# A change to a kernel

A Trainium2 kernel in Tile for eight cores. Each change is traced through the code before it is run; then its result is given, and at the end why.

## The inputs

From the reference program:

~~~python
D_MODEL = 1024
BATCH = 1
SEQ = 1024
DEPTH = 1
DEC_BATCH = 1
DEC_SEQ = 256
PAST_LEN = 128
GRID_W = 64
CHUNK = 128
A_GROUPS = 4
A_WIDTH = 512
A_GC = A_WIDTH // A_GROUPS
POOL_WINDOWS = (2, 4, 8, 16)
B_WIDTH = 512
B_GC = B_WIDTH // len(POOL_WINDOWS)
N_HEADS = 8
N_KV_HEADS = 2
HEAD_DIM = 64
C_WIDTH = N_HEADS * HEAD_DIM
KV_WIDTH = N_KV_HEADS * HEAD_DIM
Q_BLOCK = 128
ROPE_THETA = 10000.0
ROPE_PAIRS_AXIS = HEAD_DIM // 4
D_WIDTH = 512
CONV_W = 3
N_BRANCHES = 4
A_COLS = 2 * A_WIDTH
B_COLS = B_WIDTH
C_COLS = C_WIDTH + 2 * KV_WIDTH
D_COLS = 3 * D_WIDTH
G_COLS = N_BRANCHES * D_MODEL
OFF_A = 0
OFF_B = OFF_A + A_COLS
OFF_C = OFF_B + B_COLS
OFF_D = OFF_C + C_COLS
OFF_G = OFF_D + D_COLS
N_IN = OFF_G + G_COLS
N_EXPERTS = 16
D_FF_EXPERT = 1024
EC_CAPACITY = 2
ALPHA = (2 * DEPTH) ** 0.25
BETA = (8 * DEPTH) ** -0.25
LN_EPS = 1e-5
RMS_EPS = 1e-6
kernel_name = 'hybrid_bidir_encoder_two_groups'
~~~

The reference program's inputs, by name, type and shape, before any split over the cores:

~~~text
x_prompt: bfloat16 [1, 1024, 1024]
x_sample: bfloat16 [1, 256, 1024]
c_prompt: bfloat16 [1, 1024]
c_sample: bfloat16 [1, 1024]
w_ada: bfloat16 [1, 1024, 6144]
b_ada: bfloat16 [1, 6144]
w_in: bfloat16 [1, 1024, 7936]
a_ln_g: bfloat16 [1, 512]
a_ln_b: bfloat16 [1, 512]
a_ws: bfloat16 [1, 4, 128, 128]
a_bs: bfloat16 [1, 4, 128]
b_wg: bfloat16 [1, 4, 128, 128]
b_scale: bfloat16 [1, 512]
c_q_g: bfloat16 [1, 64]
c_k_g: bfloat16 [1, 64]
d_conv: bfloat16 [1, 3, 512]
p_a: bfloat16 [1, 512, 1024]
p_b: bfloat16 [1, 512, 1024]
p_c: bfloat16 [1, 512, 1024]
p_d: bfloat16 [1, 512, 1024]
w_o: bfloat16 [1, 1024, 1024]
ln1_g: bfloat16 [1, 1024]
ln1_b: bfloat16 [1, 1024]
r_w: bfloat16 [1, 1024, 16]
r_b: bfloat16 [1, 16]
e_w1: bfloat16 [1, 16, 1024, 1024]
e_w3: bfloat16 [1, 16, 1024, 1024]
e_w2: bfloat16 [1, 16, 1024, 1024]
ln2_g: bfloat16 [1, 1024]
ln2_b: bfloat16 [1, 1024]
~~~

## The kernel

This version passes the check below. Parts that the changes do not touch are left out, as marked.

~~~python
import numpy as np
from contextlib import ExitStack
import concourse.bass as bass
from concourse import mybir
from concourse.libnrt import PhysicalAddress, get_dma_mask_from_physical, logical_to_physical_core_id
F32 = mybir.dt.float32
BF = mybir.dt.bfloat16
F16 = mybir.dt.float16
AF = mybir.ActivationFunctionType
ALU = mybir.AluOpType
AX = mybir.AxisListType
GROUPS = [list(range(8))]
ALPHA = 2.0 ** 0.25
YS = 1.0 / 16
LN_EPS = 1e-5
RMS_EPS = 1e-6
OFF_C = 1536
OFF_D = 2304
OFF_G = 3840
def input_shard_spec():
    ax = ("core_a", "core_b", "hbm")
    return {
        "e_w1": (None, ax, None, None),
        "e_w3": (None, ax, None, None),
        "e_w2": (None, ax, None, None),
    }
def _core_tables():
# ... lines 28 to 32 left out
    for i in range(8):
# ... lines 34 to 39 left out
        T = np.concatenate([np.full(144, 1024), np.full(48, 256)])
# ... lines 41 to 69 left out
def _dump(nc, name, ap):
    pass
def kernel(tc, ins, outs):
    nc = tc.nc
    es = ExitStack()
    with es:
        _body(nc, tc, ins, outs, es)
def _body(nc, tc, ins, outs, es):
    V, A, G, T, SY = nc.vector, nc.scalar, nc.gpsimd, nc.tensor, nc.sync
    es.enter_context(nc.allow_non_contiguous_dma(reason="small vectors"))
# ... lines 80 to 82 left out
    d_modr = nc.dram_tensor("d_modr", [8, 2, 512], F16)
    d_kvs = nc.dram_tensor("d_kvs", [256, 704], F16)
    d_modr_in = nc.dram_tensor("d_modr_in", [2, 512], F16)
    d_kvs_in = nc.dram_tensor("d_kvs_in", [32, 704], F16)
    d_h2s_in = nc.dram_tensor("d_h2s_in", [32, 1024], F16)
    d_h2s = nc.dram_tensor("d_h2s", [256, 1024], F16)
    cst = es.enter_context(tc.tile_pool(name="cst", bufs=1))
    wx = es.enter_context(tc.tile_pool(name="wx", bufs=1))
    ps = es.enter_context(tc.psum_pool(name="ps", bufs=1))
    def bank(tag="mm", bufs=2, dt=F32, n=512):
        return ps.tile([128, n], dt, name=f"ps_{tag}", tag=tag, bufs=bufs)
    def gbank():
        return bank("gg", 2)
    cc = cst.tile([128, 792], F32, name="cc")
# ... lines 97 to 108 left out
    ident16 = cst.tile([128, 128], F16, name="ident16")
    identb = cst.tile([128, 128], BF, name="identb")
    onesb = cst.tile([128, 128], BF, name="onesb")
    V.memset(onesb[:], 1.0)
    onesf = cst.tile([128, 128], F32, name="onesf")
    V.memset(onesf[:], 1.0)
    epsr = cst.tile([128, 1], F32, name="epsr")
    V.memset(epsr[:], RMS_EPS)
    epsl = cst.tile([128, 1], F32, name="epsl")
    V.memset(epsl[:], LN_EPS)
    epsy = cst.tile([128, 1], F32, name="epsy")
    V.memset(epsy[:], LN_EPS * YS * YS)
    def rstd_of(pool, var, n, eps):
        a = pool.tile([128, 1], F32, name="rs_a", tag="rs_a", bufs=3)
        G.tensor_scalar(out=a[:n], in0=var, scalar1=eps, scalar2=None, op0=ALU.add)
        r = pool.tile([128, 1], F32, name="rs_r", tag="rs_r", bufs=3)
        G.tensor_tensor(out=r[:n], in0=a[:n], in1=negh[:n], op=ALU.pow)
        return r
    def ln_stats(pool, src, n, width):
        st = pool.tile([128, 2, 6], F32, name="bn_st", tag="bn_st", bufs=3)
        nch = width // 512
        for c in range(nch):
            V.bn_stats(out=st[:n, c, :], in_=src[:, c * 512 : (c + 1) * 512])
        mv = pool.tile([128, 2], F32, name="bn_mv", tag="bn_mv", bufs=3)
        V.bn_aggr(out=mv[:n], in_=st[:n, 0:nch, :])
        return mv, rstd_of(pool, mv[:n, 1:2], n, LN_EPS)
# ... lines 135 to 140 left out
    NRING = 9
# ... lines 142 to 149 left out
    def issue(n):
        w = wx.tile([128, 8, 512], BF, name=f"w_{n}", tag="wst", bufs=NRING)
# ... lines 152 to 174 left out
    def pump(done=0, upto=None):
        state[1] += done
        while state[0] < len(order) and state[0] < state[1] + NRING and order[state[0]] != upto:
            issue(order[state[0]])
            state[0] += 1
    keep = es.enter_context(tc.tile_pool(name="keep", bufs=1))
    x1p = keep.tile([128, 1024], F32, name="x1p")
    x1s = keep.tile([128, 256], F32, name="x1s")
    rows = keep.tile([128, 3, 1024], F16, name="rows")
    rowss = keep.tile([128, 4, 256], F16, name="rowss")
    lnr = keep.tile([128, 2, 1024], BF, name="lnr")
    lnh = keep.tile([128, 2, 512], BF, name="lnh")
    lnrs = keep.tile([128, 4, 256], BF, name="lnrs")
    xsq = keep.tile([128, 256], BF, name="xsq")
    h2b = keep.tile([128, 1024], F16, name="h2b")
    h2sb = keep.tile([128, 256], F16, name="h2sb")
    af4 = keep.tile([128, 8, 4], F32, name="af4")
    rwf = keep.tile([128, 8, 16], F32, name="rwf")
    rws = keep.tile([128, 2, 8, 32], F32, name="rws")
    rc1 = keep.tile([128, 2, 16], F32, name="rc1")
    rc0 = keep.tile([128, 2, 16], F32, name="rc0")
    aff = keep.tile([128, 8, 2, 2], F32, name="aff")
    es1 = ExitStack()
    ph = es1.enter_context(tc.tile_pool(name="ph1", bufs=1))
    sched = ExitStack()
    sched.enter_context(tc.manual_schedule())
    cT = ph.tile([128, 2, 8], BF, name="cT")
# ... lines 202 to 205 left out
    xp = ph.tile([128, 1024], BF, name="xp")
    SY.dma_start(out=xp[:], in_=ins["x_prompt"][0, bass.ds(pid * 128, 128), :])
    xs = ph.tile([72, 1024], BF, name="xs")
    V.memset(xs[32:64], 0.0)
    bac = ph.tile([128, 2], BF, name="bac")
# ... lines 211 to 219 left out
    ctb = ph.tile([128, 1120], F32, name="ctb", tag="ctb", bufs=1)
# ... lines 221 to 224 left out
    qg = ph.tile([128, 2], F32, name="qg")
    qgb = ph.tile([128, 2], BF, name="qgb")
# ... lines 227 to 229 left out
    th = ph.tile([128, 16], F32, name="cth")
    A.activation(out=th[:], in_=cT[:].rearrange("p s k -> p (s k)"), func=AF.Tanh, scale=0.5)
    A.preload_act_table_set("natural_log_exp_and_others")
    sc = ph.tile([128, 8, 2], F16, name="sc")
    V.scalar_tensor_tensor(out=sc[:].rearrange("p k s -> p s k"), in0=th[:].rearrange("p (s k) -> p s k", s=2), scalar=1.0, in1=cT[:], op0=ALU.add, op1=ALU.mult)
    modc = ph.tile([128, 4], F32, name="modc")
# ... lines 236 to 239 left out
    def x_stats(src, n):
        mv, rs = ln_stats(ph, src[:n], n, 1024)
        o = ph.tile([128, 1024], F16, name="xhat", tag="xhat", bufs=2)
        xh.append((o, src, n, mv, rs))
    xh = []
    V.scalar_tensor_tensor(out=modc[:].rearrange("p (j s) -> p j s", s=2), in0=pm[:, 0:4].rearrange("p (j s) -> p j s", s=2), scalar=0.5, in1=bac[:].unsqueeze(2).to_broadcast([128, 2, 2]), op0=ALU.mult, op1=ALU.add)
    kA = [ph.tile([128, 1280], F16, name=f"kA{g}") for g in range(2)]
    moda = ph.tile([128, 8, 4], F32, name="moda")
# ... lines 248 to 251 left out
        cx.wait_inc(cx.sems[0], i0, acquire=[moda[:]])
    V.tensor_copy(ident16[:], ident)
    V.tensor_copy(identb[:], ident)
    for o, src, n, mv, rs in xh:
        V.tensor_scalar(out=o[:n], in0=src[:n], scalar1=mv[:n, 0:1], scalar2=rs[:n, 0:1], op0=ALU.subtract, op1=ALU.mult)
    hT = ph.tile([128, 8, 160], F16, name="hT")
    hX = ph.tile([128, 8, 192], F16, name="hX")
# ... lines 259 to 269 left out
    modv = ph.tile([128, 2, 2, 8], F32, name="modv")
# ... lines 271 to 277 left out
    lgb = ph.tile([128, 2, 512], BF, name="lgb")
    SY.dma_start(out=lgb[:, 0, :], in_=ins["a_ln_g"][0:1, :].to_broadcast([128, 512]))
    SY.dma_start(out=lgb[:, 1, :], in_=ins["a_ln_b"][0:1, :].to_broadcast([128, 512]))
    bar = ph.tile([2, 512], BF, name="bar")
    for s in range(2):
        SY.dma_start(out=bar[s : s + 1, :], in_=ins["b_ada"][0:1, bass.ds(pid * 512 + 2048, 512)])
    wgb = ph.tile([128, 4, 128], BF, name="wgb")
    SY.dma_start(out=wgb[:], in_=ins["b_wg"][0].rearrange("g c d -> c g d"))
    bsc = ph.tile([128, 4], BF, name="bsc")
    SY.dma_start(out=bsc[:], in_=ins["b_scale"][0].rearrange("(g p) -> p g", p=128))
    cwb = ph.tile([128, 4, 3], BF, name="cwb")
    for j in range(3):
        SY.dma_start(out=cwb[:, :, j], in_=ins["d_conv"][0, j, :].rearrange("(g p) -> p g", p=128))
    wsr = ph.tile([128, 4, 128], BF, name="wsr")
    SY.dma_start(out=wsr[:], in_=ins["a_ws"][0].rearrange("g p q -> p g q"))
    wss = ph.tile([32, 4, 128], BF, name="wss")
    SY.dma_start(out=wss[:], in_=ins["a_ws"][0, :, bass.ds((pid % 4) * 32, 32), :].rearrange("g p q -> p g q"))
    bsb = ph.tile([128, 4, 160], BF, name="bsb")
# ... lines 296 to 309 left out
    _dump(nc, "hT", hT[:])
    def wform(dst, w, c0, src, n):
        for k in range(8):
            T.matmul(dst, lhsT=w[:, k, c0 : c0 + 128], rhs=src[:, k, 0:n], start=(k == 0), stop=(k == 7))
    v3 = lambda ap: ap.rearrange("p (a n) -> p a n", n=160)
    def rms_rope(pz, nt, gcol, dst, tags):
        n = nt * 160
        sq = ph.tile([128, 320], F32, name="rr_sq", tag="rr_sq", bufs=2)
        lr = ph.tile([128, 320], F32, name="rr_l", tag="rr_l", bufs=2)
# ... lines 319 to 335 left out
    kvm = ph.tile([128, 352], F16, name="kvm")
    kvs = ph.tile([32, 704], F16, name="kvs")
    V.memset(kvm[:, 224:288], 1.0)
    V.memset(kvs[:, 64:128], 1.0)
    qT = ph.tile([128, 4, 160], F16, name="qT")
# ... lines 341 to 354 left out
    def q_mm(j0):
        pq = bank("po", 2)
        for j in range(2):
            for k in range(8):
                for g in range(2):
                    hd = (g * 4 + j0 + j) * 64
                    T.matmul(pq[64 * g : 64 * g + 64, j * 160 : (j + 1) * 160], lhsT=wq[:, k, hd : hd + 64], rhs=hT[:, k, :], start=(k == 0), stop=(k == 7))
        return rms_rope(pq[:, 0:320], 2, 0, qT[:, j0 : j0 + 2, :], ("gg", 2))
# ... lines 363 to 368 left out
    kva = ph.tile([128, 8, 352], F16, name="kva")
# ... lines 370 to 373 left out
        cx.wait_inc(cx.sems[0], i0, acquire=[kva[:]])
# ... lines 375 to 379 left out
    vA = ph.tile([128, 512], F16, name="vA")
# ... lines 381 to 390 left out
    ug = ph.tile([128, 4, 160], F16, name="ug")
    vfs = []
    for (n, c0), pvv in zip(((32, 128), (128, 0)), pvvs):
        vf = ph.tile([128, 512], F32, name="vf", tag="xhat", bufs=2)
# ... lines 395 to 399 left out
    cwf = ph.tile([128, 4, 3], F32, name="cwf")
    zx = ph.tile([128, 4, 192], F32, name="zx")
    cv = ph.tile([128, 768], F32, name="cv")[:].rearrange("p (a n) -> p a n", n=192)
    yd = ph.tile([128, 4, 160], F16, name="yd")
    bscf = ph.tile([128, 4], F32, name="bscf")
    zb = ph.tile([128, 4, 192], F32, name="zb", tag="zbx", bufs=1)
    pool = ph.tile([128, 4, 192], F16, name="pooled")
    modr = ph.tile([2, 512], F16, name="modr")
    def pooling():
        s_a = ph.tile([128, 1024], F32, name="s_a", tag="rt1024", bufs=1)[:, 0:768].rearrange("p (a n) -> p a n", n=192)
        sbcd = ph.tile([128, 1280], F32, name="sbcd", tag="gtc", bufs=1)
# ... lines 411 to 426 left out
    def halo_mm(w, g0):
        pb = gbank()
        for j in range(2):
            wform(pb[:, j * 192 : (j + 1) * 192], w, (g0 + j) * 128, hX, 192)
        return pb[:, 0:384]
    vsm = ph.tile([128, 2, 192], F16, name="vsm")
    vS = ph.tile([128, 512], F16, name="vS")
    def unit_u(g0):
        pu = gbank()
        for j in range(2):
            wform(pu[:, j * 160 : (j + 1) * 160], wu, (g0 + j) * 128, hT, 160)
        A.activation(out=ug[:, g0 : g0 + 2, :].rearrange("p a n -> p (a n)"), in_=pu[:, 0:320], func=AF.Gelu_apprx_tanh)
        if g0:
            A.preload_act_table_set("exp_and_others")
            pump(1)
    def av_norm():
        for (n, c0), vf in zip(((32, 128), (128, 0)), vfs):
            mv, rs = ln_stats(ph, vf[:n], n, 512)
            V.scalar_tensor_tensor(out=vf[:n], in0=vf[:n], scalar=mv[:n, 0:1], in1=lgb[:n, 0, :], op0=ALU.subtract, op1=ALU.mult)
            dst = kvs[:, 192:704] if n == 32 else vA[:]
            V.scalar_tensor_tensor(out=dst, in0=vf[:n], scalar=rs[:n, 0:1], in1=lgb[:n, 1, :], op0=ALU.mult, op1=ALU.add)
        G.dma_start(out=d_kvs_in[:, :], in_=kvs[:])
        with tc.collective(replica_groups=GROUPS, shared_outs=[d_kvs[:, :]], sems=1) as cx:
            i1 = cx.remote_dma_broadcast_einops(d_kvs[:, :].rearrange("r c -> (r c)"), d_kvs_in[:, :].rearrange("r c -> (r c)"), remote_sem=cx.sems[0], repeat="R c -> S (R c)")
            cx.wait_inc(cx.sems[0], i1, acquire=[d_kvs[:, :]])
        G.dma_start(out=vsm[:], in_=d_kvs[:, 0:192].rearrange("(a p) c -> p a c", p=128))
        G.dma_start(out=vS[:], in_=d_kvs[bass.ds((pid // 4) * 128, 128), 192:704])
    def unit_x(g0):
        pb = halo_mm(tiles["wdx"], g0)
        A.activation(out=zx[:, g0 : g0 + 2, :].rearrange("p a n -> p (a n)"), in_=pb, func=AF.Copy)
        if g0:
            pump(1)
    def unit_c(g0):
        pb = halo_mm(tiles["wdc"], g0)
        zz_ = zx[:, g0 : g0 + 2, :].rearrange("p a n -> p (a n)")
        V.tensor_tensor(out=zz_, in0=zz_, in1=pb, op=ALU.mult)
        if g0:
            pump(1)
    def unit_conv(g0):
        if not g0:
            V.tensor_copy(cwf[:], cwb[:])
        for g in (g0, g0 + 1):
            V.tensor_scalar(out=cv[:, g, 1:191], in0=zx[:, g, 0:190], scalar1=cwf[:, g, 0:1], scalar2=None, op0=ALU.mult)
            V.scalar_tensor_tensor(out=cv[:, g, 1:191], in0=zx[:, g, 1:191], scalar=cwf[:, g, 1:2], in1=cv[:, g, 1:191], op0=ALU.mult, op1=ALU.add)
            V.scalar_tensor_tensor(out=cv[:, g, 1:191], in0=zx[:, g, 2:192], scalar=cwf[:, g, 2:3], in1=cv[:, g, 1:191], op0=ALU.mult, op1=ALU.add)
    def unit_b(g0):
        pb = gbank()
        for j in range(2):
            wform(pb[:, j * 160 : (j + 1) * 160], tiles["wdb"], (g0 + j) * 128, hT, 160)
        p3 = pb[:, 0:320].rearrange("p (a n) -> p a n", n=160)
        V.scalar_tensor_tensor(out=yd[:, g0 : g0 + 2, 0:128], in0=p3[:, :, 0:128], scalar=YS, in1=cv[:, g0 : g0 + 2, 8:136], op0=ALU.mult, op1=ALU.mult)
        V.scalar_tensor_tensor(out=yd[:, g0 : g0 + 2, 128:160], in0=p3[:, :, 128:160], scalar=YS, in1=cv[:, g0 : g0 + 2, 152:184], op0=ALU.mult, op1=ALU.mult)
        if g0:
            pump(1)
    def unit_z(g0):
        pb = halo_mm(tiles["wb"], g0)
        A.activation(out=zb[:, g0 : g0 + 2, :].rearrange("p a n -> p (a n)"), in_=pb, func=AF.Copy)
        if g0:
            V.tensor_scalar(out=bscf[:], in0=bsc[:], scalar1=YS, scalar2=None, op0=ALU.mult)
            pump(1)
    def unit_r():
        pr = gbank()
        for k in range(8):
            T.matmul(pr[0:2, :], lhsT=sc[:, k, :], rhs=tiles["war"][:, k, :], start=(k == 0), stop=(k == 7))
        V.scalar_tensor_tensor(out=modr[:], in0=pr[0:2, :], scalar=0.5, in1=bar[:], op0=ALU.mult, op1=ALU.add)
        SY.dma_start(out=d_modr_in[:, :], in_=modr[:])
        pump(1)
        with tc.collective(replica_groups=GROUPS, shared_outs=[d_modr[:, :, :]], sems=1) as cx:
            i2 = cx.remote_dma_broadcast_einops(d_modr[:, :, :].rearrange("r s c -> (r s c)"), d_modr_in[:, :].rearrange("s c -> (s c)"), remote_sem=cx.sems[0], repeat="R c -> S (R c)")
            cx.wait_inc(cx.sems[0], i2, acquire=[d_modr[:, :, :]])
    acc = ph.tile([128, 1280], F32, name="acc", tag="acc", bufs=1)[:].rearrange("p (a n) -> p a n", n=160)
    mT = ph.tile([128, 8, 160], F16, name="mT")
    yb = ph.tile([128, 4, 160], F16, name="yb")
    ya = ph.tile([128, 4, 160], F16, name="ya")
    yc = ph.tile([128, 4, 160], F16, name="yc")
    def gate_mm(bn, hf, d0):
# ... lines 503 to 506 left out
        if bn == "c":
            if not cgates:
                cgates.append(ph.tile([128, 1280], F32, name="gtc", tag="gtc", bufs=1))
            gt = cgates[0][:, (hf * 2 + d0 // 2) * 320 :][:, 0:320]
        else:
            gt = ph.tile([128, 320], F32, name="gt", tag="gt", bufs=2)[:]
        A.activation(out=gt, in_=pg[:, 0:320], func=AF.Tanh, scale=0.5)
        return gt
    def proj_mm(bn, yb_, hf, d0, gt):
# ... lines 516 to 525 left out
        else:
            pr_ = ph.tile([128, 320], F32, name="prd", tag="prd", bufs=2)
# ... lines 528 to 533 left out
    def filler():
# ... lines 535 to 555 left out
        wsT = ph.tile([128, 4, 160], BF, name="wsT")
        V.tensor_copy(wsT[:].rearrange("p g n -> p (g n)"), pt[:, 0:640])
        for g0 in (0, 2):
# ... lines 559 to 563 left out
            sv = ph.tile([128, 320], F32, name="sv", tag="prd", bufs=2)[:].rearrange("p (a n) -> p a n", n=160)
# ... lines 565 to 576 left out
    def fill(n=1):
        for _ in range(n):
            next(fl, None)
    rwb = ph.tile([128, 8, 16], BF, name="rwb")
    rbb = ph.tile([128, 16], BF, name="rbb")
    mvT = ph.tile([128, 2, 2, 8], F16, name="mvT")
    mvf = ph.tile([128, 2, 2, 8], F32, name="mvf")
# ... lines 584 to 596 left out
    def params_mod():
        for v in range(2):
            for s in range(2):
                SY.dma_start(out=mvT[:, v, s, :], in_=d_modr[2 + 2 * v : 4 + 2 * v, s, :].rearrange("a (p k) -> a p k", k=8))
        for v in range(3):
            SY.dma_start(out=rows[:, v, :].rearrange("p (a c) -> p a c", a=2), in_=d_modr[2 * v : 2 * v + 2, 0:1, :].rearrange("a s c -> s a c").to_broadcast([128, 2, 512]))
        for j in range(4):
            pj = slice(32 * j, 32 * j + 32)
            SY.dma_start(out=rowss[pj], in_=d_modr[j // 2 :: 2, 1:2, (j % 2) * 256 : (j % 2) * 256 + 256].rearrange("v s c -> s v c").to_broadcast([32, 4, 256]))
    sc2p = ph.tile([128, 1120], F32, name="sc2p", tag="ctb", bufs=1)[:, 0:1024]
    sc2s = ph.tile([128, 256], F32, name="sc2s")[:]
    def params_use():
# ... lines 609 to 614 left out
        rsum = ph.tile([128, 4, 16], F32, name="rsum")
        rsh = ph.tile([128, 2, 8, 16], F32, name="rsh", tag="prd", bufs=2)
# ... lines 617 to 626 left out
    qA = [ph.tile([128, 4, 128], F16, name=f"qA{g}") for g in range(2)]
    qS = [ph.tile([128, 4, 32], F16, name=f"qS{g}") for g in range(2)]
# ... lines 629 to 635 left out
    mx = ph.tile([128, 16], F32, name="mx")
    mxs = ph.tile([128, 2], F32, name="mxs")
# ... lines 638 to 660 left out
    m8 = ph.tile([128, 10], F32, name="m8")
# ... lines 662 to 664 left out
    mhi = ph.tile([128, 10], F16, name="mhi")
    V.tensor_copy(mhi[:], m8[:])
    mpd = ph.tile([128, 2, 128], F16, name="mpd")
# ... lines 668 to 685 left out
    yt = ph.tile([128, 2, 4, 2, 64], F16, name="yt")
    def finish_pv(po, s, nj):
        rc = ph.tile([128, 2, 4], F32, name="rc", tag="rc", bufs=2)
        for g in range(2):
            o3 = po[g][:, 0 : nj * 65].rearrange("p (j d) -> p j d", d=65)
            V.reciprocal(rc[:, g, 0:nj], o3[:, :, 64 - 64 * g])
            V.scalar_tensor_tensor(out=yt[:, s, 0:nj, g, :], in0=o3[:, :, g : 64 + g], scalar=YS, in1=rc[:, g, 0:nj].unsqueeze(2).to_broadcast([128, nj, 64]), op0=ALU.mult, op1=ALU.mult)
    zz = ph.tile([1, 260], F16, name="zz")
# ... lines 694 to 697 left out
    def pv_mm(r, g, pe):
        for j in range(4):
            T.matmul(po[g][:, j * 65 : j * 65 + 65], lhsT=pe[:, j * 128 : (j + 1) * 128], rhs=kva[:, r, 160 + 127 * g : 225 + 127 * g], start=False, stop=False)
    pl_ = pooling()
    next(pl_)
    prev = None
    for r in range(8):
        for g in range(2):
            pS = bank()
            T.matmul(pS[:], lhsT=kA[g][:, r * 128 : (r + 1) * 128], rhs=qA[g][:].rearrange("p j t -> p (j t)"), start=True, stop=True)
            pe = ph.tile([128, 512], F16, name="pexp", tag="pexp", bufs=3)
            A.activation(out=pe[:], in_=pS[:], func=AF.Exp)
# ... lines 710 to 723 left out
        if r >= 2:
            next(pl_, None)
    pv_mm(*prev)
    for g in range(2):
        T.matmul(po[g][:, 0:260], lhsT=zz[:, 0:128], rhs=zz[:], start=False, stop=True)
    finish_pv(po, 0, 4)
    fill(8)
# ... lines 731 to 733 left out
    for a in range(2):
        pS = bank()
        for g in range(2):
            T.matmul(pS[:, g * 128 : (g + 1) * 128], lhsT=kA[g][:, 1024 + a * 128 : 1152 + a * 128], rhs=qS[g][:].rearrange("p j t -> p (j t)"), start=True, stop=True)
        pe = ph.tile([128, 512], F16, name="pexp", tag="pexp", bufs=3)
        A.activation(out=pe[:, 0:256], in_=pS[:, 0:256], func=AF.Exp)
# ... lines 740 to 748 left out
    for j in range(4):
        T.transpose(pt[:, j * 128 : (j + 1) * 128], yt[:, 0, j].rearrange("p g d -> p (g d)"), ident16[:])
    T.transpose(pt[:, 512:640], yt[:, 1, 0].rearrange("p g d -> p (g d)"), ident16[:])
    V.tensor_copy(yc[:, :, 0:128], pt[:, 0:512].rearrange("p (j t) -> p j t", j=4))
    V.tensor_copy(yc[:, :, 128:160], pt[:, 512:640].rearrange("p (j t) -> p j t", j=4))
# ... lines 754 to 761 left out
    def stats_q(pool, src):
        st = pool.tile([128, 6], F32, name="qs_st", tag="qs_st", bufs=2)
        V.bn_stats(out=st[:], in_=src)
        mq = pool.tile([128, 2], F32, name="qs_mq", tag="qs_mq", bufs=2)
        V.bn_aggr(out=mq[:], in_=st[:])
        V.scalar_tensor_tensor(out=mq[:, 1:2], in0=mq[:, 0:1], scalar=mq[:, 0:1], in1=mq[:, 1:2], op0=ALU.mult, op1=ALU.add)
        pq_ = bank("tr", 2)
        T.matmul(pq_[:, 0:2], lhsT=m4, rhs=mq[:], start=True, stop=True)
        yield
        mm = pool.tile([128, 3], F32, name="qs_mm", tag="qs_mm", bufs=2)
        V.tensor_copy(mm[:, 0:2], pq_[:, 0:2])
        V.tensor_tensor(out=mm[:, 2:3], in0=mm[:, 0:1], in1=mm[:, 0:1], op=ALU.mult)
        V.tensor_tensor(out=mm[:, 2:3], in0=mm[:, 1:2], in1=mm[:, 2:3], op=ALU.subtract)
        rs = rstd_of(pool, mm[:, 2:3], 128, LN_EPS)
        yield mm[:, 0:1], rs[:, 0:1]
    stt = V.scalar_tensor_tensor
    sums = ph.tile([128, 8], F32, name="sums")
    sqj = ph.tile([128, 1024], F16, name="sqj", tag="xhat", bufs=2)
    def centred(src, c):
        mu = sums[:, c + 2 : c + 3]
        V.tensor_scalar(out=mu, in0=sums[:, c : c + 1], scalar1=sums[:, c + 1 : c + 2], scalar2=1.0 / 1024, op0=ALU.add, op1=ALU.mult)
        A.activation(out=sqj[:], in_=src, func=AF.Square, scale=-1.0, bias=mu, accum_out=sums[:, c + 3 : c + 4])
        a = ph.tile([128, 1], F32, name="rs_a", tag="rs_a", bufs=3)
        G.tensor_scalar(out=a[:], in0=sums[:, c + 3 : c + 4], scalar1=1.0 / 1024, scalar2=LN_EPS, op0=ALU.mult, op1=ALU.add)
        r = ph.tile([128, 1], F32, name="rs_r", tag="rs_r", bufs=3)
        G.tensor_tensor(out=r[:], in0=a[:], in1=negh, op=ALU.pow)
        return mu, r
    tp = ph.tile([128, 1024], F32, name="rt", tag="rt1024", bufs=1)
    tq = ph.tile([128, 256], F32, name="rt", tag="rt256", bufs=1)
    pys = []
    for hf in range(2):
        py = bank()
        for k in range(8):
            T.matmul(py[:], lhsT=mT[:, k, 0:128], rhs=wo[hf][:, k, :], start=(k == 0), stop=(k == 7))
        pys.append(py)
    pyq = gbank()
    for k in range(8):
        for j in range(4):
            T.matmul(pyq[32 * j : 32 * j + 32, 0:256], lhsT=mT[:, k, 128:160], rhs=wo[j // 2][:, k, (j % 2) * 256 : (j % 2) * 256 + 256], start=(k == 0), stop=(k == 7))
    for hf in range(2):
        hc = slice(hf * 512, (hf + 1) * 512)
        stt(out=tp[:, hc], in0=pys[hf][:], scalar=0.5 / YS, in1=rows[:, 0, hc], op0=ALU.mult, op1=ALU.mult)
        stt(out=tp[:, hc], in0=xp[:, hc], scalar=ALPHA, in1=tp[:, hc], op0=ALU.mult, op1=ALU.add, accum_out=sums[:, hf : hf + 1])
    mu1, rs = centred(tp[:], 0)
    stt(out=tq[:], in0=pyq[:, 0:256], scalar=0.5 / YS, in1=rowss[:, 0, :], op0=ALU.mult, op1=ALU.mult)
    stt(out=tq[:], in0=xsq[:], scalar=ALPHA, in1=tq[:], op0=ALU.mult, op1=ALU.add)
    tn = ph.tile([128, 1280], F32, name="tn", tag="acc", bufs=1)[:, 0:1024]
    stt(out=tn, in0=tp[:], scalar=mu1, in1=lnr[:, 0, :], op0=ALU.subtract, op1=ALU.mult)
    sq1 = stats_q(ph, tq[:])
    next(sq1)
    for hf in range(2):
        hc = slice(hf * 512, (hf + 1) * 512)
        stt(out=x1p[:, hc], in0=tn[:, hc], scalar=rs[:, 0:1], in1=lnr[:, 1, hc], op0=ALU.mult, op1=ALU.add, accum_out=sums[:, 4 + hf : 5 + hf])
    muq, rsq = next(sq1)
    mu2, rs2 = centred(x1p[:], 4)
    x1T = ph.tile([128, 1280], F32, name="x1T", tag="gtc", bufs=1)[:].rearrange("p (k n) -> p k n", k=8)
    for d in range(0, 8, 4):
# ... lines 819 to 821 left out
        if d:
            A.activation(out=x1T[:, d : d + 4, 0:128], in_=pt[:].rearrange("p (a n) -> p a n", a=4), func=AF.Copy)
        else:
            V.tensor_copy(x1T[:, d : d + 4, 0:128], pt[:].rearrange("p (a n) -> p a n", a=4))
    stt(out=tq[:], in0=tq[:], scalar=muq, in1=lnrs[:, 0, :], op0=ALU.subtract, op1=ALU.mult)
    stt(out=x1s[:], in0=tq[:], scalar=rsq, in1=lnrs[:, 1, :], op0=ALU.mult, op1=ALU.add)
    pt = gbank()
    for k in range(8):
        for j in range(4):
            pj = slice(32 * j, 32 * j + 32)
            T.matmul(pt[pj, k * 32 : k * 32 + 32], lhsT=x1s[pj, k::8], rhs=cc[pj, 32 * j : 32 * j + 32], start=True, stop=True)
    A.activation(out=x1T[:, :, 128:160], in_=pt[:, 0:256].rearrange("p (k n) -> p k n", k=8), func=AF.Copy)
    sq2 = stats_q(ph, x1s[:])
    next(sq2)
    stt(out=tp[:], in0=x1p[:], scalar=mu2, in1=sc2p, op0=ALU.subtract, op1=ALU.mult)
    muq2, rsq2 = next(sq2)
    lg = keep.tile([128, 2, 16], F32, name="lg")
    plt = bank()
# ... lines 840 to 844 left out
    lgT = ph.tile([128, 256], F32, name="lgT", tag="gt", bufs=2)
    A.activation(out=lgT[:, 0:128], in_=plt[:, 0:128], func=AF.Copy)
    A.activation(out=lgT[:, 128:256].rearrange("p (j t) -> p j t", j=4), in_=plt[:, 128:160].unsqueeze(1).to_broadcast([128, 4, 32]), func=AF.Copy)
    pl = bank()
    T.matmul(pl[:, 0:16], lhsT=lgT[:, 0:128], rhs=sel16, start=True, stop=True)
    pl2 = pl[:, 16:32]
    T.matmul(pl2, lhsT=lgT[:, 128:256], rhs=sel16, start=True, stop=True)
    for s, p_, mu_, rs_ in ((0, pl, mu2, rs2[:, 0:1]), (1, pl2, muq2, rsq2)):
        stt(out=lg[:, s, :], in0=rc1[:, s, :], scalar=mu_, in1=p_[:, 0:16], op0=ALU.mult, op1=ALU.subtract)
    for s, p_, mu_, rs_ in ((0, pl, mu2, rs2[:, 0:1]), (1, pl2, muq2, rsq2)):
        stt(out=lg[:, s, :], in0=lg[:, s, :], scalar=rs_, in1=rc0[:, s, :], op0=ALU.mult, op1=ALU.subtract)
    nm = keep.tile([128, 2], F32, name="nm")
    V.tensor_reduce(out=nm[:], in_=lg[:], axis=AX.X, op=ALU.min)
    sm = keep.tile([128, 2], F32, name="sm")
    for s in range(2):
        A.activation(out=lg[:, s, :], in_=lg[:, s, :], func=AF.Exp, scale=-1.0, bias=nm[:, s : s + 1], accum_out=sm[:, s : s + 1])
    rc_ = keep.tile([128, 2], F32, name="rcs")
    V.reciprocal(rc_[:], sm[:])
    V.tensor_tensor(out=aff[:].rearrange("p s q e -> p q s e"), in0=lg[:].rearrange("p q (s e) -> p q s e", e=2), in1=rc_[:].unsqueeze(2).unsqueeze(3).to_broadcast([128, 2, 8, 2]), op=ALU.mult)
    with tc.collective(replica_groups=GROUPS, shared_outs=[af4[:]], sems=1) as cx:
        i0 = cx.remote_dma_broadcast_einops(af4[:], aff[:].rearrange("p s q e -> p s (q e)"), remote_sem=cx.sems[0], rearrange="R p S f -> S p R f")
        cx.wait_inc(cx.sems[0], i0, acquire=[af4[:]])
    stt(out=h2b[:], in0=tp[:], scalar=rs2[:, 0:1], in1=rows[:, 1, :], op0=ALU.mult, op1=ALU.add)
    stt(out=tq[:], in0=x1s[:], scalar=muq2, in1=sc2s, op0=ALU.subtract, op1=ALU.mult)
    stt(out=h2sb[:], in0=tq[:], scalar=rsq2, in1=rowss[:, 1, :], op0=ALU.mult, op1=ALU.add)
    for j in range(4):
        SY.dma_start(out=d_h2s_in[:, j * 256 : (j + 1) * 256], in_=h2sb[32 * j : 32 * j + 32, :])
# ... lines 872 to 875 left out
    m = es.enter_context(tc.tile_pool(name="moe", bufs=1, reuse_waits="tile"))
    h2a = m.tile([128, 8, 1024], F16, name="h2a", tag="big", bufs=1)
    h2sa = m.tile([128, 2, 1024], F16, name="h2sa", tag="hs", bufs=1)
# ... lines 879 to 881 left out
        cx.wait_inc(cx.sems[1], i1, acquire=[h2a[:]])
        cx.wait_inc(cx.sems[2], i2, acquire=[d_h2s[:, :]])
    x1h = m.tile([128, 2, 512], F32, name="x1h")
# ... lines 885 to 892 left out
    afs = m.tile([128, 2, 2], F32, name="afs")
    for b in range(4):
        V.tensor_copy(afs[32 * b : 32 * b + 32], af4[32 * b : 32 * b + 32, b::4, 2:4])
    afr = m.tile([128, 2, 1280], F32, name="afr")
    pump(2)
    selT = m.tile([128, 2, 1024], F16, name="selT")
    selTs = m.tile([128, 2, 256], F16, name="selTs")
    sel = m.tile([128, 8, 2, 128], F16, name="sel")
    sels = m.tile([128, 2, 2, 128], F16, name="sels")
    def cmp(out, row, col, op):
        V.tensor_scalar(out=out, in0=row, scalar1=col, scalar2=None, op0=op)
    def rows_p(e, hf):
        pa = gbank()
        for i in range(4):
            r = hf * 4 + i
            T.matmul(pa[:, i * 128 : (i + 1) * 128], lhsT=af4[:, r, e : e + 1].to_broadcast([128, 128]), rhs=ident, start=True, stop=True)
        A.activation(out=afr[:, e, hf * 512 : (hf + 1) * 512], in_=pa[:], func=AF.Copy)
    def rows_s(e):
        pa = gbank()
        for r in range(8):
            T.matmul(pa[:, r * 32 : (r + 1) * 32], lhsT=af4[0:32, r, 2 + e : 3 + e].to_broadcast([32, 128]), rhs=ident[0:32, 0:32], start=True, stop=True)
        A.activation(out=afr[:, e, 1024:1280], in_=pa[:, 0:256], func=AF.Copy)
    def rank_sample(e):
# ... lines 916 to 918 left out
        for a in range(2):
            cm = m.tile([128, 256], BF, name="cmps", tag="cmps", bufs=2)
# ... lines 921 to 924 left out
            tie = m.tile([128, 128], BF, name="ties", tag="tie", bufs=4)
# ... lines 926 to 928 left out
        yield
        T.matmul(prs[:, 0:256], lhsT=onesb[:], rhs=cms[0][:], start=True, stop=False)
        for a in range(2):
            T.matmul(prs[:, a * 128 : (a + 1) * 128], lhsT=onesb[:], rhs=ties[a][:], start=False, stop=False)
        T.matmul(prs[:, 0:256], lhsT=onesb[:], rhs=cms[1][:], start=False, stop=True)
        yield
        V.tensor_scalar(out=selTs[:, e, :], in0=prs[:, 0:256], scalar1=iota32, scalar2=None, op0=ALU.is_equal)
        yield
        pt = bank("tr", 2, F16, 1024)
        for a in range(2):
            T.transpose(pt[:, a * 128 : (a + 1) * 128], selTs[:, e, a * 128 : (a + 1) * 128], ident16[:])
        A.activation(out=sels[:, :, e, :], in_=pt[:, 0:256].rearrange("p (a c) -> p a c", a=2), func=AF.Copy)
        yield
    def rank(e):
        prk = [bank("po", 2), bank("po", 2)]
        cf, tie = {}, {}
        def compare(i):
            col = af4[:, i, e : e + 1]
            tie[i] = m.tile([128, 128], BF, name="tie", tag="tie", bufs=4)
            cm = m.tile([128, 8, 128], BF, name="cmpt", tag="cmpt", bufs=3)
            cf[i] = cm[:].rearrange("p a n -> p (a n)")
            cmp(cf[i][:, 0 : (i + 1) * 128], afr[:, e, 0 : (i + 1) * 128], col, ALU.is_lt)
            if i < 7:
                cmp(cf[i][:, (i + 1) * 128 :], afr[:, e, (i + 1) * 128 : 1024], col, ALU.is_le)
            V.scalar_tensor_tensor(out=tie[i][:], in0=afr[:, e, i * 128 : (i + 1) * 128], scalar=col, in1=ult, op0=ALU.is_equal, op1=ALU.mult)
        def count(i):
            q = (i % 4) * 128
            if i:
                T.matmul(prk[i // 4][:, q : q + 128], lhsT=onesb[:], rhs=tie[i][:], start=False, stop=False)
            for hf in range(2):
                T.matmul(prk[hf][:], lhsT=onesb[:], rhs=cf[i][:, hf * 512 : hf * 512 + 512], start=(i == 0), stop=(i == 7))
            if not i:
                T.matmul(prk[0][:, q : q + 128], lhsT=onesb[:], rhs=tie[i][:], start=False, stop=False)
        compare(0)
        yield
# ... lines 964 to 975 left out
        for hf in range(2):
            pt = bank("tr", 2, F16, 1024)
            for i in range(4):
                T.transpose(pt[:, i * 128 : (i + 1) * 128], selT[:, e, (hf * 4 + i) * 128 : (hf * 4 + i + 1) * 128], ident16[:])
            A.activation(out=sel[:, hf * 4 : hf * 4 + 4, e, :], in_=pt[:, 0:512].rearrange("p (i c) -> p i c", c=128), func=AF.Copy)
        if e == 0:
# ... lines 982 to 984 left out
    afh = m.tile([128, 2, 10, 2], F16, name="afh")
    afc = m.tile([128, 2, 10], F32, name="afc")
    G.tensor_copy(afc[:, :, 0:8].rearrange("p e r -> p r e"), af4[:, :, 0:2])
    G.tensor_copy(afc[:, :, 8:10].rearrange("p e a -> p a e"), afs[:])
    G.tensor_copy(afh[:, :, :, 0], afc[:])
    G.tensor_tensor(out=afh[:, :, :, 1], in0=afc[:], in1=afh[:, :, :, 0], op=ALU.subtract)
    gt2 = m.tile([128, 2], F32, name="gt2")
    gts = m.tile([128, 2], F32, name="gts")
    def gate_of(e):
        pg = bank("tr", 2)
        for i in range(8):
            T.matmul(pg[:, 0:2], lhsT=sel[:, i, e, :], rhs=afh[:, e, i, :], start=(i == 0), stop=(i == 7))
        V.tensor_reduce(out=gt2[:, e : e + 1], in_=pg[:, 0:2], axis=AX.X, op=ALU.add)
        pg = bank("tr", 2)
        for a in range(2):
            T.matmul(pg[:, 0:2], lhsT=sels[:, a, e, :], rhs=afh[:, e, 8 + a, :], start=(a == 0), stop=(a == 1))
        V.tensor_reduce(out=gts[:, e : e + 1], in_=pg[:, 0:2], axis=AX.X, op=ALU.add)
    def gather(e, xg):
        for d in range(0, 8, 2):
            pg = gbank()
            for a2 in range(2):
                dc = slice((d + a2) * 128, (d + a2 + 1) * 128)
                for i in range(8):
                    T.matmul(pg[:, a2 * 160 : a2 * 160 + 128], lhsT=h2a[:, i, dc], rhs=sel[:, i, e, :], start=(i == 0), stop=(i == 7))
                for a in range(2):
                    T.matmul(pg[:, a2 * 160 + 128 : a2 * 160 + 160], lhsT=h2sa[:, a, dc], rhs=sels[:, a, e, 0:32], start=(a == 0), stop=(a == 1))
            V.tensor_copy(xg[:, d : d + 2, :].rearrange("p a n -> p (a n)"), pg[:, 0:320])
            yield
    def up(e, xg, aT):
        for f in range(8):
# ... lines 1015 to 1021 left out
            sa = m.tile([128, 160], F32, name="sa", tag="sa", bufs=2)
            A.activation(out=sa[:], in_=pa[:, 0:160], func=AF.Silu)
            V.scalar_tensor_tensor(out=aT[:, f, :], in0=sa[:], scalar=YS, in1=pa[:, 160:320], op0=ALU.mult, op1=ALU.mult)
            if f % 4 == 3:
                pump(2)
            yield
    xgs = [m.tile([128, 8, 160], F16, name="xg", tag="xg", bufs=2) for e in range(2)]
    aTs = [m.tile([128, 8, 160], F16, name="aT", tag="aT", bufs=2) for e in range(2)]
# ... lines 1030 to 1034 left out
    for i in range(11):
        next(r0_)
        if 3 <= i < 7:
            next(s0_)
    steps0 = [gather(0, xgs[0])] * 4 + [up(0, xgs[0], aTs[0])] * 8
    next(r1_)
    for i, g_ in enumerate(steps0):
        next(r1_, None)
        if 5 <= i < 9:
            next(s1_)
        if i == 10:
            gate_of(0)
        next(g_)
    for _ in gather(1, xgs[1]):
        pass
# ... lines 1050 to 1054 left out
    ogs = m.tile([128, 2, 1024], F16, name="ogs", tag="hs", bufs=1)
# ... lines 1056 to 1064 left out
    ysd = m.tile([128, 8, 256], F16, name="ysd")
    yrs = m.tile([128, 8, 256], F16, name="yrs")
    for r in range(0, 8, 2):
        py = gbank()
        for r2 in range(2):
            for e in range(2):
                for j in range(4):
                    T.matmul(py[32 * j : 32 * j + 32, r2 * 256 : r2 * 256 + 256], lhsT=selTs[:, e, (r + r2) * 32 : (r + r2 + 1) * 32], rhs=ogs[:, e, j * 256 : (j + 1) * 256], start=(e == 0), stop=(e == 1))
        V.tensor_copy(ysd[:, r : r + 2, :].rearrange("p a n -> p (a n)"), py[:])
    with tc.collective(replica_groups=GROUPS, shared_outs=[yrs[:]], sems=1) as cx:
        i0 = cx.remote_dma_broadcast_einops(yrs[:], ysd[:], remote_sem=cx.sems[0], rearrange="R p S f -> S p R f")
        cx.wait_inc(cx.sems[0], i0, acquire=[yrs[:]])
    def norm_of(mq, mat, eps):
        V.scalar_tensor_tensor(out=mq[:, 1:2], in0=mq[:, 0:1], scalar=mq[:, 0:1], in1=mq[:, 1:2], op0=ALU.mult, op1=ALU.add)
        yield
        pq_ = bank("tr", 2)
        T.matmul(pq_[:, 0:2], lhsT=mat, rhs=mq[:], start=True, stop=True)
        mm = m.tile([128, 3], F32, name="fs_mm", tag="fs_mm", bufs=2)
        V.tensor_copy(mm[:, 0:2], pq_[:, 0:2])
        V.tensor_tensor(out=mm[:, 2:3], in0=mm[:, 0:1], in1=mm[:, 0:1], op=ALU.mult)
        V.tensor_tensor(out=mm[:, 2:3], in0=mm[:, 1:2], in1=mm[:, 2:3], op=ALU.subtract)
        rs = m.tile([128, 1], F32, name="fs_rs", tag="fs_rs", bufs=2)
        A.activation(out=rs[:], in_=mm[:, 2:3], func=AF.Ln, bias=eps[:, 0:1])
        A.activation(out=rs[:], in_=rs[:], func=AF.Exp, scale=-0.5)
        return mm[:, 0:1], rs[:, 0:1]
    def moments(t):
        st = m.tile([128, 6], F32, name="fs_st", tag="fs_st", bufs=2)
        V.bn_stats(out=st[:], in_=t)
        mq = m.tile([128, 2], F32, name="fs_mq", tag="fs_mq", bufs=2)
        V.bn_aggr(out=mq[:], in_=st[:])
        return mq
    def final_sample():
        t = m.tile([128, 256], F32, name="ft", tag="ft256", bufs=2)[:]
        py = bank("po", 2)
        for r in range(8):
            T.matmul(py[:, :256], lhsT=ident16[:], rhs=yrs[:, r, :], start=(r == 0), stop=(r == 7))
        stt(out=t, in0=py[:, :256], scalar=1.0 / YS, in1=rowss[:, 3, :], op0=ALU.mult, op1=ALU.mult)
        stt(out=t, in0=x1s[:], scalar=ALPHA, in1=t, op0=ALU.mult, op1=ALU.add)
        mu, rs = yield from norm_of(moments(t), m4, epsl)
        stt(out=t, in0=t, scalar=mu, in1=lnrs[:, 2, :], op0=ALU.subtract, op1=ALU.mult)
        yield
        stt(out=fos[:], in0=t, scalar=rs, in1=lnrs[:, 3, :], op0=ALU.mult, op1=ALU.add)
        yield
    def final_prompt(W, src, x1, g_, b_, mat, fo, tag):
        py = bank(tag, 2)
        T.matmul(py[:, :W], lhsT=idA, rhs=x1, start=True, stop=False)
        yield
        for r in range(8):
            T.matmul(py[:, :W], lhsT=ident16[:], rhs=src[:, r, :], start=False, stop=(r == 7))
        yield
        mu, rs = yield from norm_of(moments(py[:, :W]), mat, epsy)
        t = m.tile([128, W], F32, name="ft", tag=f"ft{W}", bufs=1 if W == 512 else 2)[:]
        stt(out=t, in0=py[:, :W], scalar=mu, in1=g_, op0=ALU.subtract, op1=ALU.mult)
        yield
        stt(out=fo, in0=t, scalar=rs, in1=b_, op0=ALU.mult, op1=ALU.add)
        yield
    fos = m.tile([128, 256], BF, name="fos", tag="cmps", bufs=2)
    fins = m.tile([128, 8, 256], BF, name="fins")
    fS = final_sample()
    idA = m.tile([128, 160], F32, name="idA", tag="sa", bufs=2)[:, 0:128]
    G.tensor_scalar(out=idA, in0=ident, scalar1=ALPHA * YS, scalar2=None, op0=ALU.mult)
    og = m.tile([128, 2, 1024], F16, name="og")
    for hf in range(2):
        hc = slice(hf * 512, (hf + 1) * 512)
        for e in range(2):
            po_ = gbank()
            for f in range(8):
                T.matmul(po_[:], lhsT=aTs[e][:, f, 0:128], rhs=tiles[f"w2{e}{hf}"][:, f, :], start=(f == 0), stop=(f == 7))
            stt(out=og[:, e, hc], in0=po_[:], scalar=gt2[:, e : e + 1], in1=g2r[:, hc], op0=ALU.mult, op1=ALU.mult)
            if hf or e:
                next(fS)
    with tc.collective(replica_groups=GROUPS, shared_outs=[fins[:]], sems=1) as cx:
        i0 = cx.remote_dma_broadcast_einops(fins[:], fos[:], remote_sem=cx.sems[0], repeat="R p c -> S p R c")
        cx.wait_inc(cx.sems[0], i0, acquire=[fins[:]])
    for j in range(4):
        SY.dma_start(out=outs[1][0, :, j * 256 : (j + 1) * 256].rearrange("(r t) c -> t r c", r=8), in_=fins[32 * j : 32 * j + 32])
    ysend = m.tile([128, 8192], F16, name="ysend", tag="fy", bufs=1)
    yrecv = m.tile([128, 8192], F16, name="yrecv", tag="big", bufs=1)
    fin0 = wx.tile([128, 8, 512], BF, name="fin0", tag="wst", bufs=NRING)
    fin1 = wx.tile([128, 8, 512], BF, name="fin1", tag="wst", bufs=NRING)
    for f_ in (fin0, fin1):
        G.memset(f_[:].rearrange("p r c -> p (r c)").bitcast(F32), 0.0)
    f1v = fin1[:].rearrange("p r c -> p (r c)")
    part = lambda t, i: (t[:, 0:4096], t[:, 4096:6144], t[:, 6144:8192])[i].rearrange("p (r c) -> p r c", r=8)
    fins3 = [fin0[:]] + [f1v[:, h * 2048 : h * 2048 + 2048].rearrange("p (r c) -> p r c", r=8) for h in range(2)]
    PIECES = ((0, 64, 512), (64, 32, 256), (96, 32, 256))
    def combine(i, acts):
        t0, n, W = PIECES[i]
        for r in range(8):
            py = bank()
            for e in range(2):
                for c in range(1024 // W):
                    T.matmul(py[n * c : n * c + n, 0:W], lhsT=selT[:, e, r * 128 + t0 : r * 128 + t0 + n], rhs=og[:, e, c * W : c * W + W], start=(e == 0), stop=(e == 1))
            if r in acts:
                A.activation(out=part(ysend, i)[:, r, :], in_=py[:, 0:W], func=AF.Copy)
            else:
                V.tensor_copy(part(ysend, i)[:, r, :], py[:, 0:W])
            yield
    fop = [m.tile([128, 512], BF, name="fop", tag="cmpt", bufs=3) for h in range(2)]
    fo3 = [fop[0][:], fop[1][:, 0:256], fop[1][:, 256:512]]
    fP = [final_prompt(512, part(yrecv, 0), x1h[:, 0, :], lnh[:, 0, :], lnh[:, 1, :], m2, fo3[0], "po")]
    fP += [final_prompt(256, part(yrecv, 1 + h), x1h[:, 1, h * 256 : h * 256 + 256], lnrs[:, 2, :], lnrs[:, 3, :], m4, fo3[1 + h], ("po", "gg")[h]) for h in range(2)]
    odd = (1, 3, 5, 7)
    c0_, c1_, c2_ = combine(0, odd), combine(1, odd), combine(2, odd)
    a2a = dict(rearrange="R p S f -> S p R f")
    for _ in c0_:
        pass
    with tc.collective(replica_groups=GROUPS, shared_outs=[part(yrecv, i) for i in range(3)], sems=3) as cx:
        n0 = cx.remote_dma_broadcast_einops(part(yrecv, 0), part(ysend, 0), remote_sem=cx.sems[0], **a2a)
        for _ in c1_:
            pass
        n1 = cx.remote_dma_broadcast_einops(part(yrecv, 1), part(ysend, 1), remote_sem=cx.sems[1], **a2a)
        cx.wait_inc(cx.sems[0], n0, acquire=[part(yrecv, 0)])
        for _ in c2_:
            pass
        for f_ in fP:
            next(f_)
        n2 = cx.remote_dma_broadcast_einops(part(yrecv, 2), part(ysend, 2), remote_sem=cx.sems[2], **a2a)
        cx.wait_inc(cx.sems[1], n1, acquire=[part(yrecv, 1)])
        cx.wait_inc(cx.sems[2], n2, acquire=[part(yrecv, 2)])
    o3 = outs[0][0].rearrange("(r t) c -> t r c", r=8)
    def deliver(i):
        for arm in tc.SwitchCoreId([mybir.EngineType.Pool], n=256):
            rank = arm.logical % 8
            first = arm.logical - rank
            phys = [logical_to_physical_core_id(first + r, arm.node_id_4, trn_type="TRN2") for r in range(8)]
            to = PhysicalAddress.from_phys(phys[0])
            masks = [get_dma_mask_from_physical(p, phys[0]) for p in phys]
            cx.remote_dma(fins3[i][:, rank, :], fo3[i], remote_sem=cx.sems[i], pid=to.pnc, routing_id=to.rid, dma_engine_mask=masks[rank])
            if rank == 0:
                cx.wait_inc(cx.sems[i], sum(bin(k).count("1") for k in masks), acquire=[fins3[i]])
        t0, n, W = PIECES[i]
        for c in range(1024 // W):
            (A if c % 2 and i == 2 else SY).dma_start(out=o3[t0 : t0 + n, :, c * W : (c + 1) * W], in_=fins3[i][n * c : n * c + n])
    with tc.collective(replica_groups=GROUPS, shared_outs=fins3, sems=3) as cx:
        for i in (0, 1, 0, 0, 1, 0):
            next(fP[i])
        deliver(0)
        for i in (1, 1, 2):
            next(fP[i])
        deliver(1)
        for i in (2, 2, 2):
            next(fP[i])
        deliver(2)
    sched.close()
~~~

## The check

Each version is built for the chip and then run in the instruction-level simulator with its race detector on. The run must end, and the outputs must be finite and agree with the reference within bounds. A version can fail by a data race, a semaphore race, a deadlock, NaN or inf, wrong values, a read of memory that it has not written, or a refusal by the build. The simulator fills memory that was never written with NaN and refuses most reads of bytes that still belong to an earlier tile. Tile gives a tile its slot at its first write; tiles of one tag take their slots in the order in which the code first writes them, while other ready work may be reordered; a deadlock over slots is found when the kernel is built.

## Change 1, to the kernel above

~~~diff
--- before.py
+++ after.py
@@ -1107,14 +1107,19 @@
         yield
     def final_prompt(W, src, x1, g_, b_, mat, fo, tag):
         py = bank(tag, 2)
-        T.matmul(py[:, :W], lhsT=idA, rhs=x1, start=True, stop=False)
+        t = m.tile([128, W], F32, name="ft", tag=f"ft{W}", bufs=1 if W == 512 else 2)[:]
+        y = py[:, :W]
+        if W < 512:
+            T.matmul(y, lhsT=idA, rhs=x1, start=True, stop=False)
         yield
         for r in range(8):
-            T.matmul(py[:, :W], lhsT=ident16[:], rhs=src[:, r, :], start=False, stop=(r == 7))
-        yield
-        mu, rs = yield from norm_of(moments(py[:, :W]), mat, epsy)
-        t = m.tile([128, W], F32, name="ft", tag=f"ft{W}", bufs=1 if W == 512 else 2)[:]
-        stt(out=t, in0=py[:, :W], scalar=mu, in1=g_, op0=ALU.subtract, op1=ALU.mult)
+            T.matmul(y, lhsT=ident16[:], rhs=src[:, r, :], start=(r == 0 and W == 512), stop=(r == 7))
+        if W == 512:
+            stt(out=t, in0=x1, scalar=ALPHA * YS, in1=y, op0=ALU.mult, op1=ALU.add)
+            y = t
+        yield
+        mu, rs = yield from norm_of(moments(y), mat, epsy)
+        stt(out=t, in0=y, scalar=mu, in1=g_, op0=ALU.subtract, op1=ALU.mult)
         yield
         stt(out=fo, in0=t, scalar=rs, in1=b_, op0=ALU.mult, op1=ALU.add)
         yield
@@ -1177,8 +1182,8 @@
         cx.wait_inc(cx.sems[0], n0, acquire=[part(yrecv, 0)])
         for _ in c2_:
             pass
-        for f_ in fP:
-            next(f_)
+        for i in (0, 0, 1, 1, 2):
+            next(fP[i])
         n2 = cx.remote_dma_broadcast_einops(part(yrecv, 2), part(ysend, 2), remote_sem=cx.sems[2], **a2a)
         cx.wait_inc(cx.sems[1], n1, acquire=[part(yrecv, 1)])
         cx.wait_inc(cx.sems[2], n2, acquire=[part(yrecv, 2)])
@@ -1197,13 +1202,13 @@
         for c in range(1024 // W):
             (A if c % 2 and i == 2 else SY).dma_start(out=o3[t0 : t0 + n, :, c * W : (c + 1) * W], in_=fins3[i][n * c : n * c + n])
     with tc.collective(replica_groups=GROUPS, shared_outs=fins3, sems=3) as cx:
-        for i in (0, 1, 0, 0, 1, 0):
+        for i in (0, 0, 2, 0):
             next(fP[i])
         deliver(0)
-        for i in (1, 1, 2):
+        for i in (1, 2, 1, 1):
             next(fP[i])
         deliver(1)
-        for i in (2, 2, 2):
+        for i in (2, 2):
             next(fP[i])
         deliver(2)
     sched.close()
~~~

### Trace

1. The hunks in order.
 - Hunk 1a, `final_prompt`: `t` (tags `ft512` with bufs=1, `ft256` with bufs=2) is named at the top, and `y = py[:, :W]`. The `idA` matmul is kept only for W < 512.
 - Hunk 1b: the eight `ident16` matmuls get `start=(r == 0 and W == 512)`. For W = 512 a new `stt` writes `t` from `x1` and PSUM, then `y = t`.
 - Hunk 1c: `moments(y)` and the subtracting `stt` use `y`.
 - Hunk 2, inside the `yrecv` collective: one step of each `fP` becomes steps (0, 0, 1, 1, 2). These touch `yrecv` parts, tags "po" and "gg", and sems 0 to 2.
 - Hunk 3, in the `fins3` collective: the lists become (0,0,2,0), (1,2,1,1), (2,2).

2. Is the accumulation still opened once per bank? For W = 512, r = 0 has start True, r = 1..6 have neither flag, and r = 7 has stop. For W = 256 the `idA` matmul has start True and r = 0..7 have start False. Each `py` comes from `bank(tag, 2)`, one 2 KiB bank, so each group opens and closes once. The Trainium skill's PSUM page makes the first matmul's flag clear the written bits over the bank, and that first matmul exists in both branches.

3. Is the arithmetic the same for W = 512? Before, PSUM held `ALPHA*YS*x1 + sum`. Now `stt(out=t, in0=x1, scalar=ALPHA * YS, in1=y, op0=ALU.mult, op1=ALU.add)` gives that value. Its operands are `x1h[:, 0, :]` (F32, SBUF, 512 wide), one PSUM input and an F32 SBUF output, so VectorE has only one tensor input from PSUM. The later `stt(out=t, in0=y, ...)` has identical input and output elements and an SBUF `g_`. The scale matches `epsy`.

4. Does naming `t` earlier upset slots? The slot is taken at the first write. `ft512` has a single user, `fP[0]`. `ft256` is written first by `final_sample`, then `fP[1]` step 4, then `fP[2]` step 4, with two slots. `final_sample` is finished by then: its last `stt` into `fos` comes before the `fins` broadcast. The third tile takes the first slot, already done with.

5. Do the generators run to the end? The yields of `final_prompt`: after step 1 (bank, perhaps `idA`), after step 2 (the eight matmuls), one inside `norm_of` (step 3), after the subtract (step 4), after `fo` (step 5). `fP[0]`: two in hunk 2 plus three in the first list gives 5 before `deliver(0)`. `fP[1]`: two plus (1,1,1) gives 5 before `deliver(1)`. `fP[2]`: one, then one, one and two gives 5 before `deliver(2)`. Every `fo3[i]` is written before its send.

6. Do the small tags hold? `fs_mq` and `fs_st` are first written in the order `fP[0]` s3, `fP[1]` s3, `fP[2]` s3, with two slots. At (1, 2, 1, 1), `fP[1]` and `fP[2]` each hold one `mq`, and `fP[0]` has ended. `fs_mm` and `fs_rs` are taken at step 4: `fP[0]`, `fP[1]`, `fP[2]`, one after the other. "po" is taken by `fP[0]` and `fP[1]`, "gg" by `fP[2]`, in the old order. Two slots suffice for each.

7. Does each step 2 read `yrecv` after the wait that delivers its part? Step 2 reads `src[:, r, :]`, where `fP[0]` has `part(yrecv, 0)`, `fP[1]` has `part(yrecv, 1)` (columns 4096 to 6143) and `fP[2]` has `part(yrecv, 2)`. The code order in the collective is now: n0 sent, `c1_`, n1 sent, `cx.wait_inc(cx.sems[0], n0, acquire=[part(yrecv, 0)])`, `c2_`, then the five steps, n2 sent, `cx.wait_inc(cx.sems[1], n1, acquire=[part(yrecv, 1)])`, then the wait on sems[2].

8. By hand through (0, 0, 1, 1, 2). First trip: `fP[0]` step 1, bank only. Second: `fP[0]` step 2, eight matmuls on columns 0 to 4095, after the sems[0] wait that acquires exactly those; closed. Third: `fP[1]` step 1, `idA` times `x1h[:, 1, 0:256]`, no receive data. Fourth: `fP[1]` step 2, eight matmuls on columns 4096 to 6143. The acquire of those columns stands two statements later. Fifth: `fP[2]` step 1, no receive data.

9. Could anything else order the fourth trip after n1's data? The sems[0] wait counts only n0's increments. n1 goes to `cx.sems[1]` and no wait on it precedes the read. Having sent n1 locally says nothing of the seven peers' writes into this core. Nor does n0's arrival: the Trainium skill's DMA page says that nothing orders DMAs across the 16 engines and that completion semaphores are the ordering a kernel author has. The intervening `c2_` matmuls only spend time. No line closes this.

10. Does the dependency tracking save it? A read that precedes the acquire in code can at most hold back the later acquire; it cannot pull the peers' writes ahead of the read. Under `tc.manual_schedule()` the printed order also puts the read first. So eight PE reads on each core and the peers' DMA writes into columns 4096 to 6143 are unordered. If the data is late, the bytes are still those of `h2a`, which shares tag "big" with `yrecv`; if it came early, the values are right by luck.

11. Is `fP[2]` affected? Its step 2 is the third item of (0, 0, 2, 0), after the sems[2] wait of the earlier collective; closed. Does n2 hang? n2 needs only `c2_`'s copies into part 2 of `ysend`, and the PE stall on n0 needs only sends already issued; no cycle appears.

12. Weighing. The arithmetic, slots and step counts hold. The one fault is `fP[1]`'s step 2, moved ahead of the sems[1] wait. The unordered remote write against the PE read exists on every schedule; reading leftover `h2a` bytes depends on arrival time, so it ranks second. The forecast is a data race on `yrecv` part 1, with a stale-tile read as the nearest alternative.

Verdict before the run: it fails with a data race (chance of passing: 5 in 100).

### Result

The version failed with a data race.

~~~text
concourse.bass_interp.WorkerRaceCondition: Worker process crashed during simulation: 1 (exit code 1), 3 (exit code 1), 4 (exit code 1), 5 (exit code 1), 6 (exit code 1), 7 (exit code 1)
Worker 1 raised bass_rust.RaceCondition: Multi-core race on yrecv_2901: prior op issued by core 0, current op issued by core 0 (detected on core 0)
READ(yrecv_2901) without proper synchronization with prior op WRITE(yrecv_2901) that updates collective_3_88 to 18, but this READ only waited on collective_3_88 >= 16.
Prior Instruction I-3039 :  PL RemoteDMABroadcastHostgenTriggerAnt wait:S[Activation_88]>=116 out=[dt.float16@yrecv_2901_set+4096:[[8192, 128], [1, 2048]]] in=[dt.float16@ysend_2900_set+4096:[[8192, 128], [1, 2048]]] contiguous_bytes=512 remote_sem=104 remote_sem_name=collective_3_88 local_sem_update=SyncUpdate(sync_type='semaphore', id=132, ant_name='DMAHOSTGEN3_88', update_mode='sem-add-imm', update_value=16, update_reg=None) src_stride_d=512 src_stride_i=262144 src_stride_j=0 dst_stride_s=512 dst_stride_i=262144 dst_stride_j=0 dim_i=128 dim_j=1 dst_shared=False cce=0 cce_dtype=0 replica_gro [cut]
Current Instruction I-3135 :  PE Matmult wait:S[DMAHOSTGEN3_88]>=80 out=[dt.float32@ps_po_3132_set:[[512, 128], [1, 256]]] in=[dt.float16@yrecv_2901_set+4096:[[8192, 128], [1, 256]], dt.float16@ident16_111_set:[[128, 128], [1, 128]]] start_tensor_calc=False stop_tensor_calc=False tile_size=(128, 128) tile_position=(0, 0) ldweights=False  layer=timed_kernel
Prior Instruction Traceback:
File "kernel.py", line 76, in kernel
_body(nc, tc, ins, outs, es)
File "kernel.py", line 1181, in _body
n1 = cx.remote_dma_broadcast_einops(part(yrecv, 1), part(ysend, 1), remote_sem=cx.sems[1], **a2a)
~~~

## Trying a fix

Steps 8 and 9 found it: I-3135 is `fP[1]` reading `yrecv` from 4096 on, with 16 awaited where core 0's n1 write raises the count to 18. Declaring the `cx.sems[1]` acquire before the list supplies the wait and keeps the early step.

~~~diff
--- before.py
+++ after.py
@@ -1183,8 +1183,8 @@
         for _ in c2_:
             pass
+        cx.wait_inc(cx.sems[1], n1, acquire=[part(yrecv, 1)])
         for i in (0, 0, 1, 1, 2):
             next(fP[i])
         n2 = cx.remote_dma_broadcast_einops(part(yrecv, 2), part(ysend, 2), remote_sem=cx.sems[2], **a2a)
-        cx.wait_inc(cx.sems[1], n1, acquire=[part(yrecv, 1)])
         cx.wait_inc(cx.sems[2], n2, acquire=[part(yrecv, 2)])
     o3 = outs[0][0].rearrange("(r t) c -> t r c", r=8)
~~~

The eight matmuls of `fP[1]` now follow the acquire and wait for n1's full count. The declaration itself holds no engine, and n2 needs only the copies of `c2_`, which come earlier, so no cycle between cores forms. Step counts, banks and slots are unchanged. What remains is a second fault hidden by the race, such as one around the earlier write of `t`; nothing printed points to one, so a pass is likely. Chance of passing: 90 in 100.

The patched version passed the check.

The run confirms that the `cx.sems[1]` acquire, declared before the list, closes the race, with no second fault reported; the patched version was not run on a chip. The patch cures the fault and keeps the early second step of `fP[1]`. In PE queue order, the `idA` matmul of `fP[2]` now stands behind the wait for n1. The other place to mend is the list: the second `fP[1]` step could open the `fins3` collective instead.

## Why change 1 failed

The deciding rule is that `cx.wait_inc` by default executes nothing: it declares that the semaphore will gain a count, and this core's later reads and writes of the acquired buffers wait for it, while reads that stand earlier in the code do not. The rule is settled from the tools' source.

Before the change, `next(f_)` ran each generator once, and the matmuls on `part(yrecv, 1)` came with the second item of `(0, 1, 0, 0, 1, 0)`, after the acquire.

On a chip the harm is real: seven peers push into these columns, and nothing makes the PE wait for them. A slow peer leaves earlier bytes in the sum (not run).

The trace in hindsight. The forecast was right. Steps 8 and 9 decided it, and they hold, as do the five steps per generator and the column ranges.

Step 6 is false in "first written in the order `fP[0]` s3": `final_sample` calls `moments` and `norm_of` earlier, so it is the first of four users of those tags. It has run its three `next(fS)` by then, so two slots still suffice.

The printed pair is core 0's own n1 write; the peers' writes were equally uncovered. The possible read of `h2a` bytes was not reported, and the patched version removes that route too.

To carry over. When generator steps are moved inside a collective, find which step first reads each receive buffer that peers push into and check that the `wait_inc` acquiring that very part stands earlier in the code; an acquire of another part, or a local send's semaphore, does not cover it.
